# A change to a kernel

A Trainium2 kernel in raw Bass. Each change is traced through the code before it is run; then its result is given, and at the end why.

## The inputs

From the reference program:

~~~python
D_MODEL = 1024
BATCH = 1
SEQ = 128
DEPTH = 2
DEC_BATCH = 1
DEC_SEQ = 1024
PAST_LEN = 128
GRID_W = 64
HEAD_DIM = 64
D_POOL = D_MODEL // 4
D_ATTN = D_MODEL // 2
D_DELTA = D_MODEL // 4
D_MIX = D_POOL + D_ATTN + D_DELTA
POOL_WINDOWS = (2, 4, 8, 16)
N_POOL_GROUPS = 4
POOL_GROUP_DIM = D_POOL // N_POOL_GROUPS
N_Q_HEADS = D_ATTN // HEAD_DIM
N_KV_HEADS = 2
Q_PER_KV = N_Q_HEADS // N_KV_HEADS
D_KV = N_KV_HEADS * HEAD_DIM
N_DELTA_HEADS = D_DELTA // HEAD_DIM
CONV_K = 4
CHUNK = 64
Q_BLOCK = 128
ROPE_THETA = 10000.0
EPS = 1e-6
IN_WIDTHS = (D_POOL, D_POOL, D_ATTN, D_KV, D_KV, D_ATTN, 3 * D_DELTA, 2 * N_DELTA_HEADS, 2 * N_DELTA_HEADS, D_DELTA)
D_IN = sum(IN_WIDTHS)
kernel_name = "hybrid_pool_gqa_deltanet_diffusion_step"
~~~

The reference program's inputs, by name, type and shape:

~~~text
x_prompt: float32 [1, 128, 1024]
x_sample: float32 [1, 1024, 1024]
cache_attn_k: float32 [1, 2, 128, 2, 64]
cache_attn_v: float32 [1, 2, 128, 2, 64]
state_delta: float32 [1, 2, 2, 4, 64, 64]
c: float32 [1, 1024]
c_ctx: float32 [1024]
w_mod: float32 [2, 1024, 3072]
b_mod: float32 [2, 3072]
norm_pre: float32 [2, 1024]
norm_post: float32 [2, 1024]
w_in: float32 [2, 1024, 2832]
w_out: float32 [2, 1024, 1024]
pool_w: float32 [2, 4, 64, 64]
pool_scale: float32 [2, 256]
q_norm: float32 [2, 64]
k_norm: float32 [2, 64]
conv_w: float32 [2, 4, 768]
a_log: float32 [2, 2, 4]
dt_bias: float32 [2, 2, 4]
o_norm: float32 [2, 64]
~~~

## The kernel

This version passes the check below. Parts that the changes do not touch are left out, as marked.

~~~python
from contextlib import ExitStack
import concourse.bass as bass
from concourse import mybir
F32 = mybir.dt.float32
F32R = mybir.dt.float32r
ALU = mybir.AluOpType
ACT = mybir.ActivationFunctionType
AX_X = mybir.AxisListType.X
AX_XY = mybir.AxisListType.XY
P = 128
DEPTH = 2
D = 1024
KD = D // P
N_LAT, N_CTX = 1024, 128
T = N_LAT + N_CTX
NT = T // P
CTX = NT - 1
GRP = 384
# ... lines 19 to 25 left out
WC = 256
# ... lines 27 to 31 left out
CPAD, CW = 2, 2 + N_LAT + 2 + N_CTX + 1
# ... lines 33 to 47 left out
class Sems:
    def __init__(self, nc, ctx, stage):
        self.nc, self.ctx, self.stage, self.all = nc, ctx, stage, []
    def __call__(self, name):
        s = self.ctx.enter_context(self.nc.semaphore(f"{self.stage}_{name}"))
        self.all.append(s)
        return s
def clear(nc, sems):
    with nc.Block() as block:
        @block.sync
        def _(sp):
            numbers = sorted(s.num for s in sems.all)
            first = numbers[0]
            for n, after in zip(numbers, numbers[1:] + [None]):
                if after != n + 1:
                    sp.sem_clear(range(first, n + 1))
                    first = after
# ... lines 65 to 70 left out
        last = nc.tensor.matmul(out, a_lo(i), b_hi(i), start=False, stop=(i == n - 1))
# ... lines 72 to 81 left out
def enter(nc, io, m, l):
    with ExitStack() as ctx:
        sem = Sems(nc, ctx, "in")
        def sb(name, shape, dt=F32):
            return ctx.enter_context(nc.sbuf_tensor(f"in_{name}", shape, dt))
        with nc.sbuf_tensor("in_w", [P, 2, KD, WC], F32) as wst:
# ... lines 88 to 131 left out
        ps, h_hi, h_lo, z, zc, zu = m["ps"], m["h_hi"], m["h_lo"], m["z"], m["zc"], m["zu"]
# ... lines 133 to 141 left out
        def units(kind, cols, first=False):
            if kind == "tokens":
                return [(t, None) for t in range(NT)]
            if cols == WC and kind == "delta" and first:
# ... lines 146 to 149 left out
        first_of = {kind: products_before([k for _, _, k in CHUNKS].index(kind)) for kind in ("ba", "pool", "tokens")}
# ... lines 151 to 156 left out
        with nc.Block() as block:
# ... lines 158 to 218 left out
            def _(pool):
# ... lines 220 to 275 left out
                for t in range(NT):
                    qk = conv_tile(t, slice(0, 4)).rearrange("p b (h d) -> p b h d", d=HD)
                    nc.gpsimd.tensor_tensor(qk, qk, ssd[:, t, :].rearrange("p (b h) -> p b h", h=2).unsqueeze(3)
                                            .broadcast_to([P, 4, 2, HD]), ALU.mult)
# ... lines 280 to 292 left out
            def _(dve):
# ... lines 294 to 311 left out
                def decays():
# ... lines 313 to 315 left out
                    nc.vector.tensor_tensor(sx[:, 1], ba[:, :, 8:16],
                                            m["dtb"].unsqueeze(1).broadcast_to([P, NT, 8]), ALU.add)
# ... lines 318 to 324 left out
                    nc.vector.scalar_tensor_tensor(out=m["g"][:], in0=sp_[:, 1], scalar=-1.0,
                                                   in1=m["ea"][:].unsqueeze(1).broadcast_to([P, NT, 8]),
# ... lines 327 to 346 left out
                def rotary(t):
# ... lines 348 to 354 left out
                    nc.vector.tensor_tensor(ra, q, ssa[:, t, :].unsqueeze(2).broadcast_to([P, 10, HD]), ALU.mult)
                    dve.drain()
                    parts = ((0, 8, 0), (8, 10, 1))
                    if t == CTX:
                        for (h0, h1, i), w in zip(parts, (m["qn"], m["kn"])):
                            nc.vector.tensor_tensor(q[:, h0:h1], ra[:, h0:h1],
                                                    w.unsqueeze(1).broadcast_to([P, h1 - h0, HD]), ALU.mult)
                        return
                    for h0, h1, i in parts:
                        nc.vector.tensor_tensor(q[:, h0:h1], ra[:, h0:h1],
                                                tab[:, i].unsqueeze(1).broadcast_to([P, h1 - h0, HD]), ALU.mult)
                        for e in range(2):
                            nc.vector.tensor_tensor(
# ... lines 368 to 370 left out
                                .broadcast_to([P, h1 - h0, HD // 2]), ALU.mult)
# ... lines 372 to 381 left out
                def mod_columns(part, bank):
                    return (ps[:, bank, 2 * KD * part:2 * KD * part + 2 * KD].rearrange("p (j c) -> p j c", c=2),
                            b_col[:, KD * part:KD * part + KD].unsqueeze(2).broadcast_to([P, KD, 2]))
# ... lines 385 to 394 left out
                def gate_columns():
# ... lines 396 to 398 left out
                    nc.vector.tensor_tensor(m["gcol"][:], mod[:], npost.unsqueeze(2).broadcast_to([P, KD, 2]), ALU.mult).then_inc(gcol_done, 1)
# ... lines 400 to 413 left out
                nc.vector.scalar_tensor_tensor(out=m["scale"][:], in0=mod[:], scalar=1.0,
                                               in1=npre.unsqueeze(2).broadcast_to([P, KD, 2]), op0=ALU.add, op1=ALU.mult)
# ... lines 416 to 458 left out
            def _(pe):
# ... lines 460 to 477 left out
                def turn_x(t):
# ... lines 479 to 481 left out
                    for k in range(KD):
                        last = nc.tensor.transpose(x_banks(t)[:, k, :], xn[:, t % 2, P * k:P * k + P], m["ident"])
                    last.then_inc(x_turned, 1)
                def extra(n):
# ... lines 486 to 493 left out
                    if n == pool0:
                        pe.wait_ge(gcol_done, 1)
                        pe.wait_ge(emptied, pool0)
                        for t in range(NT):
                            last = nc.tensor.transpose(ps[:, 6, 16 * t:16 * t + 16], m["ba"][:, t * P:t * P + P],
                                                       m["ident"][0:16, 0:16])
# ... lines 500 to 510 left out
                    elif n == tok0 + 1:
                        pe.wait_ge(decay_dve, 2)
                        nc.tensor.transpose(ps[0:NT * 8, 6, 0:P], gc_mix[:].rearrange("p t x -> p (t x)"),
                                            m["ident"]).then_inc(rows_mm, 1)
                    elif turn0 <= n < turn0 + NT:
# ... lines 516 to 522 left out
                        for b in range(6):
                            last = nc.tensor.transpose(ps[:, 6 + b // 4, P * (b % 4):P * (b % 4) + P], conv_tile(t, b), m["ident"])
# ... lines 525 to 557 left out
            def _(act):
                def extra(n):
# ... lines 560 to 563 left out
                    if n == pool0 + 2:
                        act.wait_ge(ba_dve, 1)
                        act.wait_ge(rows_in, 16)
                        nc.scalar.activation(na, na, ACT.Exp)
                        nc.scalar.activation(m["ea"][:], m["alog"], ACT.Exp)
                        act.drain()
                        nc.scalar.activation(sp_, na, ACT.Ln, bias=1.0).then_inc(ba_act, 1)
                    elif n == tok0:
                        act.wait_ge(decay_dve, 2)
                        act.wait_ge(decay_mm, 1)
                        for d in range(2):
                            nc.scalar.activation(m["eg"][:, :, 4 * d:4 * d + 4],
                                                 ps[:, 7, 36 * d:36 * d + 36].rearrange("p (t h) -> p t h", h=4), ACT.Exp)
                        nc.scalar.activation(m["ekd"][:], rest, ACT.Exp)
                        for c in range(2):
                            for half in range(2):
                                src = ps[64 * half:64 * half + 64, 7, 72 + 72 * c:144 + 72 * c]
                                last = nc.scalar.activation(
                                    m["egl"][64 * half:64 * half + 64, c].rearrange("p t d h -> p (t d h)"),
                                    src.rearrange("p (x two) -> p x two", two=2)[:, :, half], ACT.Exp)
                        last.then_inc(decay_act, 1)
                    elif n == tok0 + 1:
                        act.wait_ge(rows_mm, 1)
                        nc.scalar.activation(gc_rows[:], ps[0:NT * 8, 6, 0:P], ACT.Copy).then_inc(rows_done, 1)
                    elif turn0 <= n < turn0 + NT:
                        t = n - turn0
                        act.wait_ge(turned, t + 1)
                        nc.scalar.activation(conv_tile(t, slice(0, 4)), ps[:, 6, :].rearrange("p (b c) -> p b c", c=P), ACT.Copy)
                        nc.scalar.activation(conv_tile(t, slice(4, 6)), ps[:, 7, 0:256].rearrange("p (b c) -> p b c", c=P),
                                             ACT.Copy).then_inc(tok_copied, 1)
# ... lines 594 to 607 left out
                for t in range(NT):
# ... lines 609 to 611 left out
                    nc.scalar.activation(h_f32[:, :, P * t:P * t + P], x_banks(t), ACT.Copy).then_inc(x_copied, 1)
                for g in range(T // GRP):
                    for k in range(KD):
                        tk = slice(GRP * g, GRP * g + GRP)
                        act.wait_ge(modulated, KD * g + k + 1)
                        nc.scalar.activation(h_hi[:, k, tk], h_f32[:, k, tk], ACT.Copy).then_inc(h_high, 1)
                n = gates = 0
                act.wait_ge(padded, 1)
                for i, (c0, cols, kind) in enumerate(CHUNKS):
                    for a, g in units(kind, cols, i == 0):
                        act.wait_ge(product, n + 1)
                        src = ps[:, n % NB, :]
                        if kind == "tokens":
                            nc.scalar.activation(z[:, a, c0 - O_Q:c0 - O_Q + cols], src[:, 0:cols], ACT.Copy).then_inc(emptied, 1)
                        elif kind == "ba":
                            nc.scalar.activation(m["ba"][:, GRP * g:GRP * g + GRP], src[0:16, 0:GRP], ACT.Copy).then_inc(emptied, 1)
# ... lines 628 to 632 left out
                        else:
# ... lines 634 to 636 left out
                            col = pad + GRP * g
                            last = nc.scalar.activation(dst[:, b, col:col + lat], src[:, 0:lat], ACT.Copy)
                            if lat < GRP:
                                last = nc.scalar.activation(dst[:, b, 2 * pad + N_LAT:2 * pad + T], src[:, lat:GRP], ACT.Copy)
# ... lines 641 to 670 left out
def mix_and_project(nc, io, m, l):
    with ExitStack() as ctx:
        sem = Sems(nc, ctx, "delta")
        def sb(name, shape):
            return place_in.enter_context(nc.sbuf_tensor(f"delta_{name}", shape, F32))
# ... lines 676 to 678 left out
        m["of"] = of_memory.enter_context(nc.sbuf_tensor("of", [P, NT, 256], F32))
        place_in = scan_memory
        gq1 = sb("gq1", [P, NT, 6, P])
        S = both("S", [P, S_CTX + 1, 2, HD])
# ... lines 683 to 685 left out
        D = both("D", [P, 2, 2, CHUNK])
        EK = sb("EK", [P, 2, 3 * 8 * CHUNK + 2 * 4 * HD])
        EA = [EK[:, d, 0:24 * CHUNK].rearrange("p (j a x n i) -> p j a x n i", j=3, a=2, x=2, n=2) for d in range(2)]
        kdb = [EK[:, d, 24 * CHUNK:].rearrange("p (j h e) -> p j h e", j=2, h=4) for d in range(2)]
        TR = both("TR", [P, 2, 2, 4, CHUNK])
        X, ML = both("X", [P, 4, CHUNK]), both("ML", [P, 2, 4, CHUNK])
        qg = both("qg", [P, 2, 4, HD])
        UW = both("UW", [P, 2, 4, HD])
        diag = both("diag", [P, 2, 2, 2, CHUNK])
        turn_memory.close()
        scan_memory.close()
        ps, local, of = m["ps"], m["local"], m["of"]
        zc, zu = m["zc"], m["zu"]
        kgn = [m["zz"][:, 6 * CW + 8 * HD * d:6 * CW + 8 * HD * (d + 1)].rearrange("p (j h e) -> p j h e", j=2, h=4) for d in range(2)]
        def token_blocks(t, blocks):
            return zc[:, blocks, cv_col(t):cv_col(t) + P]
        def gqp(d, t):
            x = token_blocks(t, slice(0, 6)) if d == 0 else gq1[:, t]
            return x.rearrange("p (c x) (n e) -> p c x n e", c=2, n=2)
        gb_in = [sem(f"gb_in{i}") for i in range(3)]
        kq_mm, kq_out, gram_mm, ea_out = sem("kq_mm"), sem("kq_out"), sem("gram_mm"), sem("ea_out")
        gb_add, d_exp, r0_done, t0_out = sem("gb_add"), sem("d_exp"), sem("r0_done"), sem("t0_out")
        ml_done, scaled, diag_done, zeroed = sem("ml_done"), sem("scaled"), sem("diag_done"), sem("zeroed")
        au_mm, au_out, o_mm, o_out = sem("au_mm"), sem("au_out"), sem("o_mm"), sem("o_out")
        r_out = [sem(f"r_out{d}") for d in range(2)]
        x_mm, x_out, y_mm, y_out, uw_mm, uw_out, gqp_mm, gq_out, p_out, s_mm, s_done = (
            [sem(f"{n}{d}") for d in range(2)] for n in
            ("x_mm", "x_out", "y_mm", "y_out", "uw_mm", "uw_out", "gqp_mm", "gq_out", "p_out", "s_mm", "s_done"))
        s_in, state_out_done = sem("s_in"), sem("state_out")
        pool_mm, pool_out = sem("pool_mm"), sem("pool_out")
        attn = attention(nc, io, m, l, ctx, attn_memory, au_out, o_out, state_out_done)
# ... lines 717 to 722 stand in the diff
            return local[:, L_LEVEL + LEVELS * d + i, :].unsqueeze(1).unsqueeze(1).broadcast_to([P, 2, 2, CHUNK])
        def heads(bank, off=0):
            return ps[:, bank, off:off + 4 * CHUNK].rearrange("p (h e) -> p h e", e=CHUNK)
        def mixed(x):
            return x.rearrange("p a n e -> p (a n) e")
        def pairs(x):
            return x.rearrange("p (a n) e -> p a n e", a=2)
        def place(h):
            return 2 * (h % 2) + h // 2
        def beside(a, b):
            return bass.AP(tensor=a.tensor, offset=a.offset, ap=[list(a.ap[0]), [b.offset - a.offset, 2], [1, CHUNK]])
        with nc.Block() as block:
            @block.sync
            def _(sp):
                def row_terms(j):
                    if j >= 3:
                        sp.wait_ge(gb_add, 2 * (j - 2))
                    for c in range(2):
                        sp.dma_start(GB[rows(c), j % 3], io["gc_rows"][c, turn_tile(j)].rearrange("x i -> (x i)")
                                     .partition_broadcast(CHUNK)).then_inc(gb_in[j % 3], 16)
                row_terms(0)
                row_terms(1)
                for d in range(2):
                    sp.dma_start(S[d][:, 2], layer(io["state_delta"], l)[4 * HD * d:4 * HD * d + 4 * HD, :]
                                 .rearrange("(pair x) v -> x pair v", x=P)).then_inc(s_in, 16)
                for j in range(2, STEPS):
                    row_terms(j)
                attn["cache"](sp)
                for d in range(2):
# ... lines 752 to 758 left out
            def _(pool):
# ... lines 760 to 762 left out
                def scale_tokens(j, d):
# ... lines 764 to 766 left out
                    def by(x):
                        return (x[:, t, 4 * d:4 * d + 4].rearrange("p (b h) -> p b h", h=2).unsqueeze(3)
                                .broadcast_to([P, 2, 2, HD]))
# ... lines 770 to 775 left out
                def diagonal(j, d):
                    if j >= 2:
                        pool.wait_ge(p_out[d], j - 1)
                    nc.gpsimd.tensor_tensor(
                        diag[d][:, j % 2], local[:, L_ID, :].unsqueeze(1).unsqueeze(1).broadcast_to([P, 2, 2, CHUNK]),
                        m["egl"][:, :, turn_tile(j), d, :].unsqueeze(3).broadcast_to([P, 2, 2, CHUNK]),
# ... lines 782 to 790 left out
                def first_level(j):
# ... lines 792 to 797 left out
                    for d in range(2):
                        r0 = TR[d][:, j % 2, 1]
                        nc.gpsimd.tensor_tensor(r0, local[:, L_ID, :].unsqueeze(1).broadcast_to([P, 4, CHUNK]), r0,
# ... lines 801 to 819 left out
            def _(pe):
# ... lines 821 to 847 left out
                def phase(j, name):
                    t, jj = turn_tile(j), j % 2
                    if name == "kq":
                        if j >= 1:
                            pe.wait_ge(ea_out, 2 * j)
                        for i in range(4):
                            last = nc.tensor.transpose(ps[:, 4, P * i:P * i + P], token_blocks(t, 2 * (1 - i // 2) + i % 2), m["ident"])
# ... lines 855 to 953 left out
                def output(t):
                    n_out = OUTPUT_ORDER.index(t)
# ... lines 956 to 979 left out
            def _(act):
                def copy(dst, src, done):
                    nc.scalar.activation(dst, src, ACT.Copy).then_inc(done, 1)
                def phase(j, name):
                    t, jj = turn_tile(j), j % 2
                    if name == "kq":
                        act.wait_ge(kq_mm, j + 1)
                        copy(KQ[:, jj], ps[:, 4, :].rearrange("p (x c) -> p x c", c=P), kq_out)
                    elif name == "ex":
                        for d in range(2):
                            act.wait_ge(gb_add, 2 * j + d + 1)
                            nc.scalar.activation(D[d][:], D[d][:], ACT.Exp).then_inc(d_exp, 1)
                    elif name[0] == "x":
                        for d in range(2):
                            act.wait_ge(x_mm[d], 5 * j + int(name[1]))
                            copy(X[d][:], heads(d), x_out[d])
                    elif name in ("uw0", "uw1"):
                        d = int(name[2])
                        act.wait_ge(uw_mm[d], j + 1)
                        copy(UW[d][:], ps[:, 6 + d, :].rearrange("p (x h e) -> p x h e", x=2, h=4), uw_out[d])
                    elif name in ("gpq0", "gpq1"):
                        d = int(name[3])
                        act.wait_ge(gqp_mm[d], j + 1)
                        out = token_blocks(t, slice(0, 6)) if d == 0 else gq1[:, t]
                        copy(out.rearrange("p (c x) y -> p c x y", c=2)[:, :, 0:2],
                             ps[:, 6:8, 0:2 * P].rearrange("p c (x y) -> p c x y", y=P), gq_out[d])
                    elif name == "au":
                        act.wait_ge(au_mm, j + 1)
                        copy(of[:, t, :], ps[:, 6, 0:256], au_out)
                def pooled(n):
# ... lines 1010 to 1020 stand in the diff
            @block.vector
            def _(dve):
                def phase(j, name):
                    t, jj = turn_tile(j), j % 2
                    if name == "gb":
                        dve.wait_ge(gb_in[j % 3], 32 * (j // 3 + 1))
                        if j >= 1:
                            dve.wait_ge(ea_out, 2 * j)
                        for d in range(2):
                            nc.vector.tensor_tensor(mixed(D[d][:]), GB[:, j % 3, d].rearrange("p (h i) -> p h i", i=CHUNK),
                                                    m["cmix"][:, t, 4 * d:4 * d + 4].unsqueeze(2).broadcast_to([P, 4, CHUNK]), ALU.add)
                        dve.drain()
                        for d in range(2):
                            nc.vector.tensor_tensor(mixed(D[d][:]), mixed(D[d][:]),
                                                    local[:, L_NEG + d, :].unsqueeze(1).broadcast_to([P, 4, CHUNK]),
                                                    ALU.add).then_inc(gb_add, 1)
                    elif name == "gram":
                        dve.wait_ge(gram_mm, j + 1)
                        for d in range(2):
                            dve.wait_ge(d_exp, 2 * j + d + 1)
                            nc.vector.tensor_tensor(
                                EA[d][:, j % 3].rearrange("p a x n i -> p a x (n i)"),
                                ps[:, 4:6, 0:2 * P].rearrange("p a (x c) -> p a x c", c=P),
                                D[d][:].rearrange("p a n i -> p a (n i)").unsqueeze(2).broadcast_to([P, 2, 2, P]),
                                ALU.mult).then_inc(ea_out, 1)
                    elif name[0] == "y":
                        i = int(name[1])
                        for d in range(2):
                            dve.wait_ge(y_mm[d], 5 * j + i)
# ... lines 1050 to 1090 left out
ATTN_STEPS = [(p, kt) for p, n in enumerate(STEPS_OF) for kt in range(n)]
# ... lines 1092 to 1096 left out
def attention_slots():
    first = [("hi", 0, 0), ("hi", 0, 1), ("hi", 1, 0), ("hi", 1, 1), ("max", 0, 0, None), ("max", 0, 1, None)]
    first += [("max", 1, 0, b) for b in range(4)] + [("max", 1, 1, 0), ("lo", 0, 0), ("max", 1, 1, 1), ("lo", 0, 1), ("max", 1, 1, 2),
# ... lines 1100 to 1126 left out
    return first, [sorted(s, key=lambda x: rank[x[0]]) for s in slots]
def attention(nc, io, m, l, ctx, memory, au_out, o_out, state_out_done):
    sem = Sems(nc, ctx, "attn")
    def sb(name, shape, dt=F32):
        return memory.enter_context(nc.sbuf_tensor(f"attn_{name}", shape, dt))
# ... lines 1132 to 1148 left out
    ps, z, br, of = m["ps"], m["z"], m["br"], m["of"]
    first, slots = attention_slots()
    gate_items = [x for s in slots for x in s if x[0] == "gate"]
    steps, last_pair = slots[:len(ATTN_STEPS)], [x for s in slots[len(ATTN_STEPS):] for x in s]
    turn = {}
    for item in first + [x for s in slots for x in s]:
        if item[0] in ("hi", "lo", "sum", "o"):
# ... lines 1156 to 1218 left out
        for n, item in enumerate(gate_items):
# ... lines 1220 to 1228 left out
    def gpsimd(pool):
        def split(p, i):
            n = ASKS.index((p, i))
# ... lines 1232 to 1290 left out
    def scalar(act, out):
        def copied(what, dst, src, scale=1.0):
            is_turned(act, *what)
            nc.scalar.activation(dst, src, ACT.Copy, scale=scale).then_inc(turn_copied, 1)
        def evict(item):
            if item[0] == "hi":
                _, p, i = item
                copied(item, query_columns(QH[:, p % 3], p, i), turned_columns(slice(0, P), p))
            elif item[0] == "lo":
                _, p, i = item
                r = slice(0, HD + 1)
                copied(item, query_columns(QL[r, p % 2], p, i), turned_columns(r, p))
            elif item[0] == "sum":
                p = item[1]
                if p >= 2:
                    act.wait_ge(o_done, p - 1)
                copied(item, rc[:, p % 2], ps[:, 7, :])
            elif item[0] == "o":
                t = item[1]
                copied(item, br[:, 4:6, t * P:t * P + P], ps[:, 7, 0:256].rearrange("p (b c) -> p b c", c=P), onc[:])
        def exponentials(n):
            for e in range(2):
# ... lines 1313 to 1315 left out
                nc.scalar.activation(pr[:, n % 4, e], ps[:, e, :], ACT.Exp, scale=HD ** -0.5).then_inc(p_done, 1)
        def key_high(j):
            if j == 4:
                act.wait_ge(cache_in, 32)
            for ks, k in keys_of(j):
                last = nc.scalar.activation(khl[:, ks, :, 0:HD].bitcast(F32R), k, ACT.Copy)
            last.then_inc(k_high, 1)
        def query_high(p, i):
            n = ASKS.index((p, i))
            for e in range(2):
                last = nc.scalar.activation(blocks(qhh[:, n % 4, :, HD * e:HD * e + HD], p).bitcast(F32R), queries(p, i), ACT.Copy)
            last.then_inc(q_high, 1)
        def keys_turned(j):
            act.wait_ge(k_turned, j + 1)
            nc.scalar.activation(KH[:, :, 256 * j:256 * j + 256], ps[:, K_BANKS[j], :].rearrange("p (g c) -> p g c", g=2),
                                 ACT.Copy).then_inc(k_act, 1)
        def keys_copied(j):
            act.wait_ge(k_act, j + 1)
            nc.scalar.activation(KO[0:HD, :, 256 * j:256 * j + 256], KH[0:HD, :, 256 * j:256 * j + 256],
                                 ACT.Copy).then_inc(k_copied, 1)
        for j in range(4):
            key_high(j)
        query_high(0, 0)
        keys_turned(0)
        keys_turned(1)
        query_high(0, 1)
        keys_turned(2)
        keys_turned(3)
        key_high(4)
        query_high(1, 0)
        keys_turned(4)
        evict(("hi", 0, 0))
        query_high(1, 1)
        evict(("hi", 0, 1))
        for j in range(3):
            keys_copied(j)
        evict(("hi", 1, 0))
        for j in range(3, 5):
            keys_copied(j)
# ... lines 1355 to 1365 stand in the diff
            for item in items:
                evict(item)
            if n in FIRST_COLUMNS:
                out["branches_high"](act, FIRST_COLUMNS.index(n))
            if n == FIRST_WEIGHTS:
                out["weights_high"](act, 0)
        out["scalar"](act, lambda: evict(("sum", len(PAIRS) - 1)))
    def turn_start(pe, item):
        if turn[item] >= 1:
            pe.wait_ge(turn_copied, turn[item])
        else:
            pe.wait_ge(k_act, len(K_BANKS))
    def query_turn(pe, p, i):
        n = ASKS.index((p, i))
        turn_start(pe, ("hi", p, i))
        pe.wait_ge(q_split, n + 1)
        for blk in range(4):
            last = nc.tensor.transpose(ps[:, 7, P * blk:P * blk + P], qhh[:, n % 4, blk, :], m["ident"])
        last.then_inc(turned, 1)
    def key_turn(pe, j):
        pe.wait_ge(k_split, j + 1)
        if j >= 2:
            pe.wait_ge(k_act, j - 1)
        for g in range(NKV):
            for i in range(2):
                c = 256 * g + P * i
                last = nc.tensor.transpose(ps[:, K_BANKS[j], c:c + P], khl[:, 2 * j + i, g, :], m["ident"])
        last.then_inc(k_turned, 1)
    def turns(pe, s):
        if s in KEY_TURNS:
            key_turn(pe, KEY_TURNS.index(s))
        if s in QUERY_TURNS:
            query_turn(pe, *ASKS[QUERY_TURNS.index(s)])
    def tensor(pe, out):
        def work(item):
            if item[0] == "hi":
                query_turn(pe, *item[1:])
            elif item[0] == "lo":
                _, p, i = item
                n = ASKS.index((p, i))
                turn_start(pe, item)
                pe.wait_ge(mx_read, call_number[p, i, None if p == 0 else 3] + 1)
                for blk in range(4):
                    last = nc.tensor.transpose(ps[0:HD + 1, 7, P * blk:P * blk + P], ql[:, n % 4, blk, 0:HD + 1], m["ident"])
                last.then_inc(turned, 1)
            elif item[0] == "max":
# ... lines 1412 to 1423 left out
                else:
                    col = 256 * i + P * (blk % 2)
                    for c in range(3):
                        last = nc.tensor.matmul(ps[:, bank + c, 0:GRP], QH[:, p % 3, blk // 2, col:col + P],
# ... lines 1428 to 1447 left out
            elif item[0] == "o":
                t = item[1]
                turn_start(pe, item)
                pe.wait_ge(o_ready, t + 1)
                for b in range(2):
                    last = nc.tensor.transpose(ps[:, 7, P * b:P * b + P], of[:, t, P * b:P * b + P], m["ident"])
                last.then_inc(turned, 1)
        def scores(n):
            p, kt = ATTN_STEPS[n]
            k = key_tile(p, kt)
            ks = slice(P * k, P * k + P)
            if n == 0:
                pe.wait_ge(mx_read, early)
                pe.wait_ge(ones_done, 1)
                pe.wait_ge(k_copied, len(K_BANKS))
            if kt == 0:
                is_turn_copied(pe, "lo", p, 1)
            for e in range(2):
                if n >= 1:
                    pe.wait_ge(p_done, 2 * (n - 1) + e + 1)
                g = groups(p)[e]
                nc.tensor.matmul(ps[:, e, :], KH[:, g, ks], QH[:, p % 3, e, :], start=True, stop=False)
                nc.tensor.matmul(ps[:, e, :], KO[0:HD + 1, g, ks], QL[0:HD + 1, p % 2, e, :],
                                 start=False, stop=True).then_inc(st_done, 1)
        def weighted_values(n):
            p, kt = ATTN_STEPS[n]
            if kt == 0 and p >= 2:
                pe.wait_ge(o_done, p - 1)
            pe.wait_ge(p_done, 2 * n + 2)
            for e in range(2):
                nc.tensor.matmul(ps[HD * e:HD * e + HD, 2 + p % 2, :], values(p, kt, e), pr[:, n % 4, e],
# ... lines 1479 to 1486 stand in the diff
        for n, items in enumerate(steps):
            if n + 1 < len(ATTN_STEPS):
                scores(n + 1)
            for item in items:
                work(item)
            weighted_values(n)
        out["tensor"](pe, lambda: work(("sum", len(PAIRS) - 1)))
    def vector(dve, out):
        def maximum(p, i, blk):
            n, a = call_number[p, i, blk], ASKS.index((p, i))
            bank = call_bank(n)
            if blk in (None, 0):
                dve.wait_ge(q_split, a + 1)
            dve.wait_ge(mx_product, n + 1)
            if p == 0:
                nc.vector.tensor_reduce(ql[:, a % 4, :, HD], ps[:, bank, :].rearrange("p (h c) -> p h c", c=P), AX_X,
                                        ALU.max).then_inc(mx_read, 1)
            else:
                nc.vector.tensor_reduce(ql[:, a % 4, blk, HD:HD + 1], ps[:, bank:bank + 3, 0:GRP], AX_XY,
                                        ALU.max).then_inc(mx_read, 1)
        def work(item):
            if item[0] == "max":
                maximum(*item[1:])
            elif item[0] == "recip":
                _, p, i = item
                is_turn_copied(dve, "sum", p)
                x = rc[:, p % 2, P * i:P * i + P]
                nc.vector.reciprocal(x, x).then_inc(recip, 1)
            elif item[0] == "norm":
                p = item[1]
# ... lines 1517 to 1524 left out
                        rows = slice(HD * g, HD * g + HD)
                        for par in range(2):
                            a, b = (x[rows].rearrange("p (n a c) -> p a n c", a=2, c=P)[:, par] for x in (acc, r))
                            last = nc.vector.tensor_tensor(br[HD * par:HD * par + HD, 2 * g:2 * g + 2, P * CTX:P * CTX + P],
                                                           a, b, ALU.mult)
                    last.then_inc(o_done, 1)
            elif item[0] == "gate":
                n = gate_items.index(item)
                dve.wait_ge(g_in[n % 2], 16 * (n // 2 + 1))
                if item == ("gate", 0):
                    dve.wait_ge(o_done, 1)
                    x, g = br[:, 0:4, P * CTX:P * CTX + P], gt[:, n % 2].rearrange("p (e c) -> p e c", c=P)
                else:
                    k, c0, w = gate_columns(item)
                    if len(item) == 2:
                        dve.wait_ge(o_done, item[1] + 1)
                    elif k in (4, 5):
                        is_turn_copied(dve, "o", min(CTX, (c0 + w - 1) // P))
                    x = (br[:, k] if k < 6 else m["pbr"][:, k - 6])[:, c0:c0 + w]
                    g = gt[:, n % 2, 0:w]
                nc.vector.tensor_tensor(x, x, g, ALU.mult).then_inc(gated, 1)
            elif item[0] == "osum":
                dve.wait_ge(o_sq, 1)
                nc.vector.tensor_reduce(oss, osq[:].rearrange("p t (h d) -> p t h d", d=HD), AX_X,
                                        ALU.add).then_inc(o_ss, 1)
            elif item[0] == "oscale":
                t = item[1]
                dve.wait_ge(o_root, 1)
                o = of[:, t].rearrange("p (h d) -> p h d", d=HD)
                nc.vector.tensor_tensor(o, o, oss[:, t].unsqueeze(2).broadcast_to([P, 4, HD]), ALU.mult).then_inc(o_ready, 1)
# ... lines 1555 to 1564 stand in the diff
            if n == FIRST_WEIGHTS:
                out["weights_low"](dve, 0)
        out["vector"](dve, normalize_last)
    def first_columns_gated(eng):
        eng.wait_ge(gated, max(gate_items.index(("gate", 4)), gate_items.index(("gate", 5, 2))) + 1)
    def all_but_last_gated(eng):
        eng.wait_ge(gated, len(gate_items) - 1)
    def all_gated(eng):
        eng.wait_ge(gated, len(gate_items))
    def queries_turned(eng):
        is_turned(eng, "lo", len(PAIRS) - 1, 1)
    def scores_done(eng):
        eng.wait_ge(st_done, 2 * len(ATTN_STEPS))
    def values_done(eng):
        eng.wait_ge(pv_done, 2 * len(ATTN_STEPS))
    return {"cache": cache, "sync": sync, "gpsimd": gpsimd, "scalar": scalar, "turns": turns, "tensor": tensor, "vector": vector,
            "sems": sem, "first_columns_gated": first_columns_gated, "all_but_last_gated": all_but_last_gated, "all_gated": all_gated,
# ... lines 1582 to 1587 stand in the diff
COLS = [slice(0, GRP), slice(GRP, T)]
LATE_ORDER = (0, 1, 2, 4, 5, 6, 7, 3)
W_PLACE = (None, 2, 3, 4, 5, 6, 0, 1)
def out_bank(t):
    return 4 * (t % 2)
def project_out(nc, io, m, l, ctx, attn):
    sem = Sems(nc, ctx, "out")
    def sb(name, shape, dt=F32):
        return ctx.enter_context(nc.sbuf_tensor(f"out_{name}", shape, dt))
    def both(name, shape):
        with nc.sbuf_tensor(f"out_{name}", shape, F32) as raw:
            pass
        return raw, sb(f"{name}_lo", shape, F32R)
    b_early = sb("b_early", [P, KD, GRP], F32R)
    wst0, w_lo0 = both("w0", [P, D])
    sb("gap0", [P, 576])
    b_late = sb("b_late", [P, KD, T - GRP], F32R)
    sb("gap1", [P, 2048])
    wst, w_lo = both("w", [P, KD - 1, D])
    sb("gap2", [P, 672])
    w_hi = sb("w_hi", [P, KD, D], F32R)
    sb("gap3", [P, 256])
    w_hi0 = sb("w_hi0", [P, D], F32R)
    ss, rs, half = sb("ss", [P, NT]), sb("rs", [P, NT]), sb("half", [P, 2])
    flat = m["z"][:].rearrange("p t c -> p (t c)")
    grow = m["zz"][:, 6 * CW:6 * CW + 2 * D].rearrange("p (c d) -> p c d", d=D)
    x = flat[:, 2 * D:4 * D].rearrange("p (i d) -> p i d", d=D)
    y = [flat[:, 4 * D:5 * D], flat[:, 5 * D:6 * D]]
    x_in, y_out = ([sem(f"{n}{i}") for i in range(2)] for n in ("x_in", "y_out"))
    w_in = [sem(f"w_in{k}") for k in range(KD)]
    w_high, w_split, high, low = sem("w_high"), sem("w_split"), sem("high"), sem("low")
    spread, grow_done = sem("spread"), sem("grow_done")
    product, summed, root, scaled, added = (sem(n) for n in ("product", "summed", "root", "scaled", "added"))
    ps, br = m["ps"], m["br"]
# ... lines 1622 to 1642 left out
            w_block(k)
        attn["scores_done"](sp)
        w_block(6)
        w_block(7)
        attn["values_done"](sp)
        for t in range(NT):
            if t >= 2:
                sp.wait_ge(added, t - 1)
            load_x(nc, io, sp, l, t, x[:, t % 2, :], x_in[t % 2])
            if t >= 1:
                sp.wait_ge(added, t)
                sp.dma_start(layer(io["y"], l)[P * (t - 1):P * t, :], y[(t - 1) % 2]).then_inc(y_out[(t - 1) % 2], 16)
        for i in range(2):
            sp.wait_ge(added, NT + i)
            sp.dma_start(layer(io["y"], l)[P * (NT - 1):P * NT, 512 * i:512 * i + 512],
                         y[(NT - 1) % 2][:, 512 * i:512 * i + 512]).then_inc(y_out[(NT - 1) % 2], 16)
        for i in range(2):
            sp.wait_ge(y_out[i], 16 * ((NT + 1 - i) // 2) + (16 if i == (NT - 1) % 2 else 0))
    def branches_high(act, k):
        if k == 0:
            attn["first_columns_gated"](act)
        nc.scalar.activation(b_early[:, k], branch(k)[:, COLS[0]], ACT.Copy).then_inc(high, 1)
    def branches_low(dve, k):
        dve.wait_ge(high, k + 1)
        nc.vector.tensor_tensor(branch_low(k, COLS[0]), branch(k)[:, COLS[0]], b_early[:, k].bitcast(F32),
                                ALU.subtract).then_inc(low, 1)
    def weights_high(act, k):
        act.wait_ge(w_in[k], 16)
        nc.scalar.activation(w_high_part(k), w_raw(k), ACT.Copy).then_inc(w_high, 1)
    def weights_low(dve, k):
# ... lines 1673 to 1681 stand in the diff
                attn["all_gated"](act)
            nc.scalar.activation(b_late[:, k], branch(k)[:, COLS[1]], ACT.Copy).then_inc(high, 1)
        def squares(t):
            act.wait_ge(product, t + 1)
            if t >= 2:
                act.wait_ge(y_out[t % 2], 16 * (t // 2))
            if t == NT - 1:
                nc.scalar.activation(y[t % 2][:, 0:512], ps[:, out_bank(t), :], ACT.Square, accum_out=half[:, 0:1])
                act.wait_ge(product, t + 2)
                nc.scalar.activation(y[t % 2][:, 512:D], ps[:, out_bank(t) + 1, :], ACT.Square,
                                     accum_out=half[:, 1:2]).then_inc(summed, 1)
            else:
                nc.scalar.activation(y[t % 2], banks(t), ACT.Square, accum_out=ss[:, t:t + 1]).then_inc(summed, 1)
        attn["scores_done"](act)
        for k in range(1, KD):
            weights_high(act, k)
        copy_last_sum()
        squares(0)
        attn["values_done"](act)
        attn["all_but_last_gated"](act)
        for k in LATE_ORDER:
            late_high(k)
        for t in range(1, NT):
            squares(t)
    def gpsimd(pool):
        for t in range(NT):
            pool.wait_ge(summed, t + 1)
            if t == NT - 1:
                nc.gpsimd.tensor_tensor(ss[:, t:t + 1], half[:, 0:1], half[:, 1:2], ALU.add)
                pool.drain()
            nc.gpsimd.tensor_scalar(rs[:, t:t + 1], ss[:, t:t + 1], 1.0 / D, EPS, ALU.mult, ALU.add)
            pool.drain()
            nc.gpsimd.tensor_tensor(rs[:, t:t + 1], rs[:, t:t + 1], m["mhalf"][:, 0:1], ALU.pow).then_inc(root, 1)
            if t < NT - 1:
                pool.wait_ge(scaled, t + 1)
                pool.wait_ge(x_in[t % 2], 16 * (t // 2 + 1))
                nc.gpsimd.tensor_tensor(y[t % 2], y[t % 2], x[:, t % 2, :], ALU.add).then_inc(added, 1)
    def vector(dve, normalize_last):
        def scale(t):
            dve.wait_ge(root, t + 1)
            c = 1 if t == CTX else 0
            if t == NT - 1:
                dve.wait_ge(x_in[t % 2], 16 * (t // 2 + 1))
                for i in range(2):
                    part = slice(512 * i, 512 * i + 512)
                    nc.vector.scalar_tensor_tensor(out=y[t % 2][:, part], in0=ps[:, out_bank(t) + i, :], scalar=rs[:, t:t + 1],
                                                   in1=grow[:, c, part], op0=ALU.mult, op1=ALU.mult)
                    dve.drain()
                    nc.vector.tensor_tensor(y[t % 2][:, part], y[t % 2][:, part], x[:, t % 2, part], ALU.add).then_inc(added, 1)
            else:
                nc.vector.scalar_tensor_tensor(out=y[t % 2], in0=banks(t), scalar=rs[:, t:t + 1], in1=grow[:, c, :],
                                               op0=ALU.mult, op1=ALU.mult).then_inc(scaled, 1)
# ... lines 1734 to 1740 stand in the diff
            nc.vector.tensor_tensor(branch_low(k, COLS[1]), branch(k)[:, COLS[1]], b_late[:, k].bitcast(F32),
                                    ALU.subtract).then_inc(low, 1)
# ... lines 1743 to 1753 stand in the diff
        def products(t, k, halves):
            c0 = P * t
            for part in range(3):
                a = branch_low(k, slice(c0, c0 + P)) if part == 2 else b_high(k, c0, c0 + P)
                for i in halves:
                    b = (w_low(k) if part == 1 else w_high_part(k))[:, 512 * i:512 * i + 512]
                    last = nc.tensor.matmul(ps[:, out_bank(t) + i, :], a, b, start=(k == 0 and part == 0),
                                            stop=(k == KD - 1 and part == 2))
            return last
        pe.wait_ge(low, KD)
        for t in range(NT):
            if t >= 2:
                pe.wait_ge(scaled, t - 1)
            if t == 3:
                pe.wait_ge(low, 2 * KD)
            if t == NT - 1:
                for i in range(2):
                    for k in range(KD):
                        last = products(t, k, (i,))
                    last.then_inc(product, 1)
                continue
            for k in range(KD):
                if t == 0:
                    pe.wait_ge(w_split, k + 1)
                last = products(t, k, (0, 1))
                if t == 0 and k == 5:
                    last_sum()
            last.then_inc(product, 1)
    return {"sync": sync, "branches_high": branches_high, "branches_low": branches_low, "scalar": scalar, "gpsimd": gpsimd,
            "vector": vector, "tensor": tensor, "sems": sem, "weights_high": weights_high, "weights_low": weights_low,
            "grow_copy": grow_copy, "spread_rows": spread_rows}
def build(nc, io):
    with ExitStack() as ctx:
        def sb(name, shape, dt=F32):
            return ctx.enter_context(nc.sbuf_tensor(name, shape, dt))
        m = {}
        masks = m["masks"] = sb("masks", [P, N_MASK, P])
        m["ident"] = masks[:, M_ID, :]
        m["mhalf"] = sb("mhalf", [P, 96])
        m["ps"] = ctx.enter_context(nc.psum_tensor("ps", [P, 8, 512], F32))
        for name, shape in (("poolw", [P, 2, P]), ("cols", [P, 66]), ("rows", [P, 208]), ("ea", [P, 8]), ("shift", [P, KD, 2]),
                            ("scale", [P, KD, 2]), ("gcol", [P, KD, 2]), ("g", [P, NT, 8]), ("local", [P, N_LOCAL, CHUNK]),
# ... lines 1796 to 1806 left out
        with nc.sbuf_tensor("zz", [P, zw], F32) as zz:
# ... lines 1808 to 1814 left out
        const_in = ctx.enter_context(nc.semaphore("const_in"))
# ... lines 1816 to 1825 left out
        with nc.Fori(0, DEPTH) as l:
            with ExitStack() as part:
                m["h_hi"] = part.enter_context(nc.sbuf_tensor("h_hi", [P, KD, T], F32R))
                with nc.sbuf_tensor("h_f32", [P, KD, T], F32) as h_f32:
                    m["h_f32"] = h_f32
                m["h_lo"] = part.enter_context(nc.sbuf_tensor("h_lo", [P, KD, T], F32R))
                enter(nc, io, m, l)
            with ExitStack() as part:
                with nc.sbuf_tensor("pbr", [P, 2, T], F32) as pbr:
                    m["pbr"] = pbr
                m["pbr_lo"] = part.enter_context(nc.sbuf_tensor("pbr_lo", [P, 2, T], F32R))
# ... lines 1837 to 1865 left out
def kernel(x_prompt, x_sample, cache_attn_k, cache_attn_v, state_delta, c, c_ctx, w_mod, b_mod, norm_pre, norm_post,
# ... lines 1867 to 1887 left out
    io = {n: nc.dram_tensor(f"in_{n}", v.shape, mybir.dt.from_np(v.dtype), kind="ExternalInput").ap() for n, v in arrays.items()}
    outs = {"y": (DEPTH, T, D), "new_k": (DEPTH, P, NKV * HD), "new_v": (DEPTH, P, NKV * HD),
            "new_state": (DEPTH, 2 * NDH * HD, HD)}
    for n, shape in outs.items():
# ... lines 1892 to 1895 left out
    r = run_bass_kernel_spmd(nc, [{f"in_{n}": np.ascontiguousarray(v) for n, v in arrays.items()}], core_ids=[0]).results[0]
# ... lines 1897 to 1900 left out
~~~

## The check

Each version is built for the chip and then run in the instruction-level simulator with its race detector on. The run must end, and the outputs must be finite and agree with the reference within bounds. A version can fail by a data race, a semaphore race, a deadlock, NaN or inf, wrong values, a read of memory that it has not written, or a refusal by the build. The simulator fills memory that was never written with NaN and refuses most reads of bytes that still belong to an earlier tile. The race detector takes semaphore waits and drains, with what follows from them, as order. Queue order serves between TensorE's matmuls and transposes, except in the row-tile case below; on another engine it does not order a compute instruction's write after an earlier compute instruction's read, whatever the distance. It also counts as data races, when nothing orders them, two engines on one PSUM bank and 32-partition quadrant, reads included; two matmuls from different row tiles of one tiling mode into one bank and quadrant; and two Pool instructions in which different Q7 cores both read or both write the same 16 partitions, the cores being counted from each operand's start partition. A wait on an engine's compute instruction covers its earlier compute instructions. Most reads of SBUF or PSUM bytes last written under another tensor's name are refused, padding included.

## Change 1, to the kernel above

~~~diff
--- before.py
+++ after.py
@@ -717,6 +717,7 @@
         attn_memory.close()
         of_memory.close()
         out = project_out(nc, io, m, l, ctx, attn)
+        warm = ctx.enter_context(nc.sbuf_tensor("warm", [P, 1], F32))
         def rows(c):
             return slice(CHUNK * c, CHUNK * c + CHUNK)
         def level_mask(i, d):
@@ -1010,11 +1011,12 @@
                     act.wait_ge(pool_mm, n + 1)
                     nc.scalar.activation(m["pbr"][:, n // 3, GRP * (n % 3):GRP * (n % 3) + GRP], ps[:, POOL_BANKS[n], 0:GRP], ACT.Copy,
                                          scale=m["psc"][:, n // 3:n // 3 + 1]).then_inc(pool_out, 1)
+                nc.scalar.activation(warm[:], m["ident"][:, 0:1], ACT.Exp)
                 phase(0, "kq")
-                for n in range(3):
+                for n in range(2):
                     pooled(n)
                 phase(0, "ex")
-                for n in range(3, 6):
+                for n in range(2, 6):
                     pooled(n)
                 delta_order(phase, ("kq", "ex"))
                 attn["scalar"](act, out)
@@ -1355,11 +1357,12 @@
         act.wait_ge(on_in, 32)
         evict(("hi", 1, 1))
         act.wait_ge(state_out_done, 32)
-        for q in range(4):
-            out["grow_copy"](act, q)
-        for item in first[4:]:
+        for item in first[4:-1]:
+            if item in SPREADS:
+                out["grow_copy"](act, SPREADS.index(item))
             evict(item)
         exponentials(0)
+        evict(first[-1])
         for n, items in enumerate(steps):
             if n + 1 < len(ATTN_STEPS):
                 exponentials(n + 1)
@@ -1479,8 +1482,8 @@
                                  start=(kt == 0), stop=(kt == STEPS_OF[p] - 1)).then_inc(pv_done, 1)
         for item in first[4:-1]:
             work(item)
-            if item[:3] == ("max", 1, 0):
-                out["spread_rows"](pe, item[3])
+            if item in SPREADS:
+                out["spread_rows"](pe, SPREADS.index(item))
         pe.wait_ge(cache_in, 32)
         scores(0)
         work(first[-1])
@@ -1555,10 +1558,11 @@
         for item in first[4:]:
             work(item)
         def normalize_last():
-            for item in last_pair:
-                work(item)
+            for items in steps[-2:] + [last_pair]:
+                for item in items:
+                    work(item)
         for n, items in enumerate(steps):
-            for item in items:
+            for item in items if n < len(steps) - 2 else []:
                 work(item)
             if n in FIRST_COLUMNS:
                 out["branches_low"](dve, FIRST_COLUMNS.index(n))
@@ -1582,6 +1586,7 @@
             "queries_turned": queries_turned, "scores_done": scores_done, "values_done": values_done}
 FIRST_COLUMNS = range(61, 69)
 FIRST_WEIGHTS = 69
+SPREADS = [("max", 0, 0, None), ("max", 0, 1, None)] + [("max", 1, 0, b) for b in range(4)] + [("max", 1, 1, 0), ("max", 1, 1, 1)]
 K_BANKS = (7, 6, 7, 6, 7)
 KEY_TURNS = (2, 3, 4, 5, 6)
 QUERY_TURNS = (8, 10, 12, 14)
@@ -1673,9 +1678,10 @@
         dve.wait_ge(w_high, k + 1)
         nc.vector.tensor_tensor(w_low(k), w_raw(k), w_high_part(k).bitcast(F32), ALU.subtract).then_inc(w_split, 1)
     def grow_copy(act, q):
-        c, i = divmod(q, 2)
+        c, i = divmod(q, 4)
         act.wait_ge(spread, q + 1)
-        nc.scalar.activation(grow[:, c, 512 * i:512 * i + 512], ps[:, 3, :], ACT.Copy).then_inc(grow_done, 1)
+        nc.scalar.activation(grow[:, c, 256 * i:256 * i + 256], ps[:, 3, 256 * (q % 2):256 * (q % 2) + 256],
+                             ACT.Copy).then_inc(grow_done, 1)
     def scalar(act, copy_last_sum):
         def late_high(k):
             if k == 3:
@@ -1734,7 +1740,7 @@
         for k in range(1, KD):
             weights_low(dve, k)
         normalize_last()
-        dve.wait_ge(grow_done, 4)
+        dve.wait_ge(grow_done, 8)
         scale(0)
         for n, k in enumerate(LATE_ORDER):
             dve.wait_ge(high, KD + n + 1)
@@ -1743,11 +1749,12 @@
         for t in range(1, NT):
             scale(t)
     def spread_rows(pe, q):
-        c, i = divmod(q, 2)
-        if q >= 1:
-            pe.wait_ge(grow_done, q)
-        for b in range(4):
-            last = nc.tensor.matmul(ps[:, 3, P * b:P * b + P], m["gcol"][:, 4 * i + b, c:c + 1].broadcast_to([P, P]), m["ident"],
+        c, i = divmod(q, 4)
+        if q >= 2:
+            pe.wait_ge(grow_done, q - 1)
+        for b in range(2):
+            col = 256 * (q % 2) + P * b
+            last = nc.tensor.matmul(ps[:, 3, col:col + P], m["gcol"][:, 2 * i + b, c:c + 1].broadcast_to([P, P]), m["ident"],
                                     start=True, stop=True)
         last.then_inc(spread, 1)
     def tensor(pe, last_sum):
~~~

### Trace

1. The hunks in order.
   - `mix_and_project`: adds `warm`, `[P, 1]` F32, after `project_out`'s buffers.
   - ACT of the scan: adds an Exp of `m["ident"][:, 0:1]` into `warm`. `phase(0, "ex")` moves from after three `pooled` calls to after two.
   - `attn["scalar"]`: the four up-front `grow_copy` calls become eight, one at each item of `SPREADS`. `evict(first[-1])` moves behind `exponentials(0)`.
   - `attn["tensor"]`: `spread_rows` is called at each item of `SPREADS`.
   - `attn["vector"]`: the items of `steps[-2:]` move into `normalize_last`.
   - `SPREADS`: a list of 8 items.
   - `grow_copy`: copies 256 columns from one half of PSUM bank 3.
   - `vector` of `project_out`: the wait on `grow_done` goes from 4 to 8.
   - `spread_rows`: two matmuls of 128 columns into half `q % 2` of bank 3, and the wait becomes `grow_done >= q - 1`, only from q = 2.

2. `warm`. The only access printed is the write by ACT, and nothing reads it, so it cannot hand NaN on. The source `m["ident"]` is a mask already used by the transposes. An Exp from SBUF to SBUF is legal on ScalarE. Its address follows `half` on a stack that overlays the closed `attn_memory` and `of_memory`. Whether those bytes belong to a scan or attention buffer cannot be formed from the printed lines. If they do, an unordered write is possible there; this stays open.

3. `phase(0, "ex")` after `pooled(1)`. It waits `gb_add` at 1 and 2, which DVE raises in phase "gb" after `gb_in[0] >= 32`; for j = 0 there is no `ea_out` wait. The SP queue issues `row_terms(0)` first, without a wait. DVE therefore does not need `pooled(2)` on any printed line. `pooled(2)` still waits `pool_mm >= 3` and the increments keep their order. The PE lines around the pool products are left out, so a tighter cycle cannot be seen.

4. Indices of the spread. `divmod(q, 4)` for q = 0 gives c = 0, i = 0; q = 3 gives (0, 3); q = 4 gives (1, 0); q = 7 gives (1, 3). The matmuls read `gcol[:, 2 * i + b, c]`: columns 0, 1 at i = 0 and 6, 7 at i = 3, all KD = 8. The copy writes `grow[:, c, 256 * i:256 * i + 256]`, up to 1024. Source half `256 * (q % 2)` equals the matmuls' `col`. Values and coverage agree, and `dve.wait_ge(grow_done, 8)` equals eight increments.

5. Presence of the items. `first` starts with four "hi", then ("max",0,0,None), ("max",0,1,None), four ("max",1,0,b), ("max",1,1,0), ("lo",0,0), ("max",1,1,1), ("lo",0,1). With `first[4:-1]` all eight `SPREADS` items occur, in list order, so PE and ACT both make eight calls with q = 0..7. Deadlock: PE at q waits for copy q-2, and ACT at copy q waits for spread q, which PE issues without needing copy q. At ("lo",0,0) ACT has done copy 6 and waits `turned`; PE reaches that transpose after spread 6. No cycle shows.

6. Is each half of bank 3 protected against overwrite? Spread 2 writes half 0 and waits `grow_done >= 1`, so copy 0 is done. Spread 7 writes half 1 and waits `grow_done >= 6`, so copies 0 to 5 are done, copy 5 being the last reader of half 1. By address the double buffering is right.

7. Is the bank protected? Both halves are `ps[:, 3, ...]`, one 2 KiB bank, all four quadrants. ACT runs `act.wait_ge(spread, 1)`, then reads columns 0 to 255. PE, after spread 0, runs `work(("max", 0, 1, None))` and then spread 1 with no `grow_done` wait, because q = 1 is below 2, and writes columns 256 to 511. The Trainium skill's PSUM page states that two different engines on one bank and quadrant collide even at disjoint columns, and that the guard must go by bank and quadrant, not address.

8. Could the intervening item order spread 1 after copy 0? The waits of a "max" item are partly left out. For PE to be ordered after copy 0, some engine must wait on an ACT increment at or after that copy. After copy 0 ACT does nothing for a "max" item in `evict`, then goes to copy 1, whose own wait is `spread >= 2`, raised by spread 1 itself. So the only ACT increment between copy 0 and spread 1 is `grow_done` = 1. The printed waits on `grow_done` are those of `spread_rows` from q = 2 and DVE's wait for 8. DVE's `mx_read` rests on `q_split` and `mx_product`, neither of which includes the copy. Nor is the opposite order given: copy 0 waits only for `spread >= 1`, so it need not come after spread 1. The pair is unordered.

9. A middle trip: spread 4 waits `grow_done >= 3`, meaning copies 0 to 2. Copy 3 reads half 1 once `spread >= 4`, while spread 4 writes half 0. The same gap. The last trip: spread 7 needs copies 0 to 5, while copy 6 of half 0 may be running. The old form waited `grow_done >= q`, which emptied the whole bank before each new write.

10. ACT order near the scores. `exponentials(0)` now precedes `evict(first[-1])`; PE likewise issues `scores(0)` before `work(first[-1])`. `scores(0)` waits for `turn_copied` of ("lo",0,1), which lies in `first[4:-1]` if it is not the last item; the remaining items are left out. Nothing printed turns this into a cycle.

11. DVE's deferral. The items of the last two steps now run after `weights_low(dve, 1..7)`, which wait `w_high`, raised by ACT after `scores_done`. ACT's last sum copy waits on an earlier `o_done`. Which items stand in those steps, and which waits guard the `w` blocks, is left out. Any trouble there comes later than the spread, at the far end of attention.

12. Weighing. Steps 7 to 9 give an unordered PE write and ACT read on bank 3 in all quadrants, starting with q = 1, on every schedule. The possible overlap of `warm` would be the same class. The late DVE deferral is open but comes later. The forecast is a data race reported as a PSUM bank conflict between `spread_rows(1)` and `grow_copy(0)`.

Verdict before the run: it fails with a data race (chance of passing: 4 in 100).

### Result

The version failed with a data race.

~~~text
PsumBankConflict: PSUM bank conflict (core 0): Activation READ(ps) and the earlier PE WRITE(ps) both use PSUM bank 3, partitions 0-31, and nothing orders them: the earlier instruction is PE instruction #4688 and engine Activation is only synchronized with PE instructions through #4682.
Prior Instruction I-7832 :  PE Matmult out=[dt.float32@ps_set+1920:[[4096, 128], [1, 128]]] in=[dt.float32@masks_set:[[768, 128], [1, 128]], dt.float32@gcol_set+6:[[16, 128], [0, 128]]] start_tensor_calc=True stop_tensor_calc=True tile_size=(128, 128) tile_position=(0, 0)  update:S[out_spread]++1
Current Instruction I-9947 : ACT Activation wait:S[out_spread]>=1 out=[dt.float32@zz_set+6942:[[9294, 128], [1, 256]]] in=[dt.float32@ps_set+1536:[[4096, 128], [1, 256]], 0, 1, 0] func=ActivationFunctionType.Copy  update:S[out_grow_done]++1
~~~

## Trying a fix

Step 7 found it: `spread_rows(1)` is PE #4688 (ps+1920) and `grow_copy(0)` the ACT read (ps+1536), ordered only through #4682. The guard must drain all of bank 3 before every refill, the slip of step 9 included: wait for `grow_done` at q from q = 1.

~~~diff
--- before.py
+++ after.py
@@ -1751,6 +1751,6 @@
     def spread_rows(pe, q):
         c, i = divmod(q, 4)
-        if q >= 2:
-            pe.wait_ge(grow_done, q - 1)
+        if q >= 1:
+            pe.wait_ge(grow_done, q)
         for b in range(2):
             col = 256 * (q % 2) + P * b
~~~

Spread q now follows copy q - 1, and copy q already follows spread q, so writes and reads of bank 3 alternate for all eight. No cycle arises: copy q - 1 stands in ACT's order before any item that PE reaches after spread q. Interleaving, halves and the final count of 8 stay. The left-out `call_bank`, the address of `warm` and DVE's deferred items may still hide a later race or deadlock, which keeps the odds moderate. Chance of passing: 72 in 100.

The patched version passed the check.

The run confirms that the one wait closes the bank conflict and that the conflict hid no second fault that the check finds; the patched version was not run on a chip. The patch cures the fault. It gives up the overlap of filling one half of bank 3 while the other is copied, so the halves remain only as addresses. The doubts about `call_bank`, `warm` and DVE's deferred items did not come true in this run, though no hunk was tested alone.

## Why change 1 failed

The rule that decides is the bank rule of the Trainium skill's PSUM page: two engines that access one bank and quadrant at the same time collide whatever the columns. Before the change, `if q >= 1: pe.wait_ge(grow_done, q)` emptied the whole bank before each refill.

A chip is exposed too: where the two accesses overlap in time, that page reports `PSUM_COLLISION` and wrong read data. That overlap is not run here.

The trace in hindsight. The decision fell in step 7, with step 8 ruling out another order; step 12 named the exact pair. Steps 2, 3, 10 and 11 rested partly on left-out lines and said so. The patched version keeps `warm`, the earlier `phase(0, "ex")`, the moved `evict(first[-1])` and the deferred items of `steps[-2:]`, so in the simulator none of these open doubts is a fault; the chip is not run.

To carry over. When a change lets two of TensorE, ScalarE and VectorE share one PSUM bank, as here by double-buffering its halves, check that the waits order each access of one engine against each access of the other to the same bank and quadrant, reads included, since disjoint columns give no protection.
